# A change to a kernel

A Trainium2 kernel in raw Bass. Each change is traced through the code before it is run; then its result is given, and at the end why.

## The inputs

From the reference program:

~~~python
D_MODEL = 1024
BATCH = 1
SEQ = 256
DEPTH = 1
DEC_BATCH = 8
DEC_SEQ = 4
PAST_LEN = 2048
PAGE_SIZE = 128
HEAD_DIM = 64
ROPE_DIM = HEAD_DIM // 4
ROPE_THETA = 500000.0
SWA_Q_HEADS = 8
SWA_KV_HEADS = 2
SWA_WINDOW = 128
DIL_PAIRS = ((128, 1), (512, 4), (2048, 16))
DIL_KV_HEADS = 4
DIL_Q_HEADS = DIL_KV_HEADS * len(DIL_PAIRS)
DIL_MAX_WINDOW = 2048
MEM_TOKENS = 256
MEM_HEADS = 4
N_BRANCHES = 3
N_EXPERTS = 32
TOP_K = 4
D_FF = D_MODEL
SWIGLU_LIMIT = 7.0
SWIGLU_ALPHA = 1.702
BLOCK = 128
MOE_BLOCK = 128
RMS_EPS = 1e-5
IN_SPLITS = (SWA_Q_HEADS * HEAD_DIM, SWA_KV_HEADS * HEAD_DIM, SWA_KV_HEADS * HEAD_DIM,
             DIL_Q_HEADS * HEAD_DIM, DIL_KV_HEADS * HEAD_DIM, DIL_KV_HEADS * HEAD_DIM,
             MEM_HEADS * HEAD_DIM, N_BRANCHES * D_MODEL)
IN_WIDTH = sum(IN_SPLITS)
kernel_name = 'hybrid_swa_dilated_mem_moe_step'
_drawn_inputs = setup_inputs
def setup_inputs(seed: int = 0) -> dict:
    key = jax.random.key(seed)
    ks = jax.random.split(key, 26)
    f32 = jnp.float32
    def nrm(k, shape, scale):
        return jax.random.normal(k, shape, f32) * scale
    def gain(k, shape):
        return 1.0 + 0.05 * jax.random.normal(k, shape, f32)
    d = D_MODEL
    la = min(SWA_WINDOW, PAST_LEN)
    lb = min(DIL_MAX_WINDOW, PAST_LEN)
    kva = (DEPTH, DEC_BATCH, la, SWA_KV_HEADS, HEAD_DIM)
    kvb = (DEPTH, DEC_BATCH, lb, DIL_KV_HEADS, HEAD_DIM)
    kvm = (DEPTH, DEC_BATCH, MEM_TOKENS, MEM_HEADS, HEAD_DIM)
    wa = SWA_Q_HEADS * HEAD_DIM
    wb = DIL_KV_HEADS * HEAD_DIM
    wc = MEM_HEADS * HEAD_DIM
    return {
        'x_prompt': nrm(ks[0], (BATCH, SEQ, d), 1.0),
        'x_sample': nrm(ks[1], (DEC_BATCH, DEC_SEQ, d), 1.0),
        'cache_swa_k': nrm(ks[2], kva, 1.0),
        'cache_swa_v': nrm(ks[3], kva, 1.0),
        'cache_dil_k': nrm(ks[4], kvb, 1.0),
        'cache_dil_v': nrm(ks[5], kvb, 1.0),
        'cache_mem_k': nrm(ks[6], kvm, 1.0),
        'cache_mem_v': nrm(ks[7], kvm, 1.0),
        'mem_prompt': nrm(ks[8], (BATCH, MEM_TOKENS, d), 1.0),
        'norm_attn': gain(ks[9], (DEPTH, d)),
        'norm_mem': gain(ks[10], (DEPTH, d)),
        'w_in': nrm(ks[11], (DEPTH, d, IN_WIDTH), d ** -0.5),
        'w_mem_kv': nrm(ks[12], (DEPTH, d, 2 * wc), d ** -0.5),
        'sinks': nrm(ks[13], (DEPTH, SWA_Q_HEADS), 0.5),
        'w_br_a': nrm(ks[14], (DEPTH, wa, d), wa ** -0.5),
        'w_br_b': nrm(ks[15], (DEPTH, wb, d), wb ** -0.5),
        'w_br_c': nrm(ks[16], (DEPTH, wc, d), wc ** -0.5),
        'w_out': nrm(ks[17], (DEPTH, d, d), d ** -0.5),
        'norm_ffn': gain(ks[18], (DEPTH, d)),
        'w_router': nrm(ks[19], (DEPTH, d, N_EXPERTS), d ** -0.5),
        'b_router': nrm(ks[20], (DEPTH, N_EXPERTS), 0.01),
        'w_gate_up': nrm(ks[21], (DEPTH, N_EXPERTS, d, 2 * D_FF), d ** -0.5),
        'b_gate_up': nrm(ks[22], (DEPTH, N_EXPERTS, 2 * D_FF), 0.01),
        'w_down': nrm(ks[23], (DEPTH, N_EXPERTS, D_FF, d), D_FF ** -0.5),
        'b_down': nrm(ks[24], (DEPTH, N_EXPERTS, d), 0.01),
        'norm_final': gain(ks[25], (d,)),
    }
def setup_inputs(seed=0):
    import zlib
    import numpy as np
    out = dict(_drawn_inputs(seed))
    spreads = {}
    factors = {'sinks': 8.0, 'b_gate_up': 8.0, 'b_down': 8.0}
    for name, (base, spread) in spreads.items():
        noise = np.random.default_rng([zlib.crc32(name.encode()), seed]).standard_normal(out[name].shape)
        drawn = base * np.exp(spread * noise) if base else spread * noise
        out[name] = jnp.asarray(drawn.astype(out[name].dtype))
    for name, factor in factors.items():
        out[name] = (out[name] * factor).astype(out[name].dtype)
    return out
~~~

## The kernel

This version passes the check below. Parts that the changes do not touch are left out, as marked.

~~~python
from contextlib import ExitStack
import numpy as np
import concourse.bass as bass
from concourse import mybir
F32 = mybir.dt.float32
BF16 = mybir.dt.bfloat16
I32 = mybir.dt.int32
U32 = mybir.dt.uint32
ALU = mybir.AluOpType
ACT = mybir.ActivationFunctionType
AX = mybir.AxisListType
P = 128
D = 1024
KC = D // P
SEQ = 256
NB_S, NQ_S = 8, 4
NS = NB_S * NQ_S
# ... lines 18 to 22 left out
TT = SEQ + NS
# ... lines 24 to 28 left out
NOV = (TT * TOPK) // BT
# ... lines 30 to 60 left out
    before = new_i <= i[:, None]
# ... lines 62 to 91 left out
def lay_params(gain_rows, sinks, b_router, w_router):
    return np.ascontiguousarray(np.concatenate([
        gain_rows.reshape(3, KC, P).transpose(2, 0, 1).reshape(P, 3 * KC),
# ... lines 95 to 97 left out
        w_router.reshape(KC, P, NE).transpose(1, 0, 2).reshape(P, KC * NE),
        gain_rows[2].reshape(4, P, 2).transpose(1, 0, 2).reshape(P, KC)], 1), dtype=np.float32)
NPARAM = 3 * KC + 8 + 2 + NE + KC * NE + KC
CONST_AT = constants()[1]
NCONST = sum(n for _, n in CONST_AT.values())
def build(nc, d):
    es = ExitStack()
    with es:
# ... lines 106 to 109 left out
        SLOT = 2048
        ring = sb("ring", 12 * SLOT)
        cst = sb("cst", NCONST)
        x_tok = sb("x_tok", 3 * D)
        h_tok = sb("h_tok", 3 * D)
        hT = sb("hT", KC * TT)
        late = sb("late", 3 * 768 + 3 * TT + 2 * LM + 2 * 1024)
# ... lines 117 to 119 left out
        qT = sb("qT", 12 * TT)
        kT = late[:, 2304:2304 + 3 * TT]
# ... lines 122 to 130 left out
        wblk = [ring[:, i * 2 * SLOT:(i + 1) * 2 * SLOT].rearrange("p (k n) -> p k n", n=512) for i in (0, 1)]
# ... lines 132 to 142 left out
        gT = gate_area[:, 0:24 * TT].rearrange("p (m t) -> p m t", t=TT)
        mem_tok = gate_area[:, 0:2 * D].rearrange("p (t n) -> p t n", n=D)
        memT = gate_area[:, 2 * D:4 * D].rearrange("p (k t) -> p k t", t=2 * P)
# ... lines 146 to 149 left out
        x_v = x_tok.rearrange("p (t n) -> p t n", n=D)
        h_v = h_tok.rearrange("p (t n) -> p t n", n=D)
        oT = h_tok[:, 0:8 * TT].rearrange("p (k t) -> p k t", t=TT)
        hT_v = hT.rearrange("p (k t) -> p k t", t=TT)
        kv = kv_tok.rearrange("p (t n) -> p t n", n=768)
        mkv = mkv_tok.rearrange("p (t n) -> p t n", n=512)
        qT_v = qT.rearrange("p (c t) -> p c t", t=TT)
        kT_v = kT.rearrange("p (c t) -> p c t", t=TT)
# ... lines 158 to 160 left out
        gain_v = params[:, 0:24].rearrange("p (g k) -> p g k", k=KC)
# ... lines 162 to 164 left out
        wrt_v = params[:, 34 + NE:34 + NE + KC * NE].rearrange("p (k e) -> p k e", e=NE)
        gain_pair = params[:, NPARAM - KC:NPARAM]
        bias_raw = [pT[:, 512 * i:512 * (i + 1)] for i in (0, 1)]
        bias_gu = mkv_tok[:, 0:1024].bitcast(BF16)
        b_dn = hT[0:NE, 0:D]
        gateT = hT[0:NE, D:D + TT]
        selT = cring[:, 4552:4552 + TT]
# ... lines 172 to 186 left out
        ps = es.enter_context(nc.psum_tensor("ps", [P, 8 * 512], F32))
        def bank(i, n=1):
            return ps[:, i * 512:(i + n) * 512]
        names = """x0_in x1_in x2_in mem_in id_in cst_in params_in tail_self wblk0_in wblk1_in kc0_in kc1_in
        out_dma copy_dma v_self zeros sumsq root rstd ssum_ready hn_v hn_done tr_done tr_evicted proj_done
        proj_evicted rope_done gate_done gate_evicted gates_ready
# ... lines 193 to 196 left out
        sel_ready gath_done xg_evicted xt_done xt_ready gu_done g_ready sig_ready act_ready at_done at_evicted
        y_done y_evicted gu_used d_used selb_ready
        gain_in selg_ready selt_done selt_evicted sc_done sc_added fin_done x2_split g2_in x2_sums last_in""".split()
        S = {n: sem(n) for n in names}
        NSLOT = 7
# ... lines 202 to 205 left out
        def wblk_ready(eng, i):
            eng.wait_ge(S[f"wblk{i % 2}_in"], 16 * sum(wblk_dmas[i % 2:i + 1:2]))
        def wait_wblk_used(eng, i):
            if i <= W_MEM:
                eng.wait_ge(S["proj_done"], min(3 * i + 3, 17))
            elif i in W_GATE:
                eng.wait_ge(S["gate_done"], 4 * (i - 5))
# ... lines 213 to 217 left out
        NU = len(units)
        C_HEADS = (0, 2, 1, 3)
        def unit_shape(u):
            t, br, _ = units[u]
# ... lines 222 to 244 left out
        TR_H, TR_Q = 10, 13
# ... lines 246 to 253 left out
        assert len(tr_groups) == TR_H + TR_Q
        def tr_bank(g):
            return bank(6 + g % 2) if g < TR_H else bank(g % 2)
        def tr_view(g):
            pieces, dst, _ = tr_groups[g]
# ... lines 259 to 282 left out
        def sc_bank(n, t):
            if isinstance(n, int) and n < NPAIR:
                return (6, 4, 6)[t]
            return (0, 2, 6)[t]
        def selt_bank(n):
            return 6 if isinstance(n, int) and n == NPAIR else 4
# ... lines 289 to 321 left out
        lT = area(2432, 384)
        r_cnt = area(2214, 4)
        g_final = area(2400, D)
        pair_buf = [late[:, 0:2 * SLOT]] + [ring[:, 2 * SLOT * i:2 * SLOT * (i + 1)] for i in (0, 1, 4, 5, 2, 3)]
        stream = [("g", 0, k) for k in range(4)]
        for e in range(1, NE):
            stream += [("g", e, k) for k in range(4)] + [("d", e - 1, j) for j in range(2)]
        stream += [("d", NE - 1, j) for j in range(2)]
        place = {piece: i for i, piece in enumerate(stream)}
        LAST = stream[-1]
        def pair_at(kind, b, k):
            if isinstance(b, int):
                i = place[(kind, b, k)]
                return i % NSLOT, 16 * (i // NSLOT + 1)
            i = k if kind == "g" else 4 + k
            fixed = len(range(i, len(stream), NSLOT))
            return i, 16 * (b + (fixed - NE + 1))
# ... lines 339 to 350 stand in the diff
            pieces, at = kt_group(cslot[b % 2], gi)
            n = len(pieces) * P
            copy(kTs2[b % 2][:, at:at + n], kt_bank(g)[:, 0:n]).then_inc(S[done], 1)
        @block.sync
        def _(sp):
            sp.dma_start(x_v[:, 0, :], d["x_prompt"][0, 0:P, :]).then_inc(S["x0_in"], 16)
            sp.dma_start(x_v[:, 1, :], d["x_prompt"][0, P:SEQ, :]).then_inc(S["x1_in"], 16)
            sp.dma_start(x_v[0:NS, 2, :], d["x_sample"].rearrange("b i n -> (b i) n")).then_inc(S["x2_in"], 16)
            sp.dma_start(ident, d["consts"][:, 0:P]).then_inc(S["id_in"], 16)
            sp.dma_start(params, d["params"]).then_inc(S["params_in"], 16)
            w_in = d["w_in"][0].rearrange("(k p) n -> p k n", p=P)
            w_out = d["w_out"][0].rearrange("(k p) n -> p k n", p=P)
            def load_wblk(i):
                dst, s = wblk[i % 2], S[f"wblk{i % 2}_in"]
                if i >= 2:
                    wait_wblk_used(sp, i - 2)
                if i in W_QKV:
                    a, b = qkv_cols[i]
                    sp.dma_start(dst[:, :, 0:b - a], w_in[:, :, a:b]).then_inc(s, 16)
                elif i == W_MEM:
                    sp.dma_start(dst, d["w_mem_kv"][0].rearrange("(k p) n -> p k n", p=P)).then_inc(s, 16)
                elif i in W_GATE:
                    a = GATE0 + 512 * (i - 6)
                    sp.dma_start(dst, w_in[:, :, a:a + 512]).then_inc(s, 16)
                elif i in W_BR:
# ... lines 376 to 382 left out
            def copy_cache():
                if copies:
                    x, b = copies.pop(0)
                    n = (LB - NQ_S) * 256
                    src = d[f"cache_dil_{x}"][0, b].rearrange("r h n -> (r h n)")[NQ_S * 256:]
                    dst = d[f"dil_{x}_s"][0, b].rearrange("r h n -> (r h n)")[0:n]
                    sp.dma_start(dst.rearrange("(a n) -> a n", a=64), src.rearrange("(a n) -> a n", a=64)) \
                        .then_inc(S["copy_dma"], 16)
            def load_cache(i):
# ... lines 392 to 396 left out
                else:
# ... lines 398 to 400 left out
                    elif b == 2:
                        sp.wait_ge(S["s_scores_done"], 1)
                    elif b == 3:
# ... lines 404 to 414 left out
            def store_new_kv():
                sp.wait_ge(S["proj_evicted"], 17)
# ... lines 417 to 426 left out
                                    kv[0:NS, 2, a:b]).then_inc(S["out_dma"], 16)
                    outs += 2
                for x, a in (("k", 0), ("v", 256)):
                    sp.dma_start(d[f"mem_{x}_p"][0, 0].rearrange("(t p) h n -> p t (h n)", p=P),
                                    mkv[:, :, a:a + 256]).then_inc(S["out_dma"], 16)
                    outs += 1
                assert 16 * outs == KV_OUT
            load_wblk(0)
            sp.dma_start(cst[:, P:], d["consts"][:, P:]).then_inc(S["cst_in"], 16)
            for i in range(1, 9):
                load_wblk(i)
                if i >= 2:
                    copy_cache()
            sp.wait_ge(S["tr_evicted"], TR_H + TR_Q)
            load_cache(0)
            load_cache(1)
# ... lines 443 to 454 stand in the diff
                dst = d[f"swa_{x}_s"][0].rearrange("b r h n -> b (r h n)")[:, 0:n]
                sp.dma_start(dst.rearrange("b (a n) -> b a n", a=16), src.rearrange("b (a n) -> b a n", a=16)) \
                    .then_inc(S["copy_dma"], 16)
            for i in range(2, 12):
                load_cache(i)
            load_wblk(12)
            for i in range(12, 16):
                load_cache(i)
            load_wblk(13)
            def load_pair(i):
                kind, e, k = stream[i]
                dst, done = pair_buf[i % NSLOT], pair_in[i % NSLOT]
                if kind == "g":
                    src = d["w_gate_up"][0, e, 256 * k:256 * (k + 1), :].rearrange("(p c) n -> p (c n)", c=2)
                else:
                    src = d["w_down"][0, e, 512 * k:512 * (k + 1), :].rearrange("(p c) n -> p (c n)", c=4)
# ... lines 471 to 475 left out
            def wait_pair_used(i):
                kind, e, k = stream[i]
                if kind == "g":
                    sp.wait_ge(S["gu_used"], 8 * e + 2 * k + 2)
                elif k == 0:
# ... lines 481 to 488 left out
            while copies:
                copy_cache()
# ... lines 491 to 499 left out
            def load_dyn(kind, k, b, e):
# ... lines 501 to 504 left out
                i, _ = pair_at(kind, b, k)
# ... lines 506 to 534 left out
        def _(pool):
# ... lines 536 to 542 left out
            def split_bias(c):
                raw = bias_raw[c % 2]
                dst = bias_gu[:, 512 * c:512 * c + 512]
# ... lines 546 to 557 left out
            pool.wait_ge(S["pv_done"], NU)
# ... lines 559 to 568 left out
            pool.dma_start(g_final, d["norm_final"].unsqueeze(0).to_broadcast([P, D])).then_inc(S["gain_in"], 16)
# ... lines 570 to 575 left out
        def _(act_e):
# ... lines 577 to 589 left out
            def scale_rows(src, dst, rows, n):
                act_e.activation(dst, src, ACT.Copy, scale=norm_st[0:rows, 16 + n:17 + n]).then_inc(S["hn_done"], 1)
            act_e.wait_ge(S["rstd"], 1)
            scale_rows(x_v[:, 1, :], h_v[:, 1, :], P, 1)
            for n in range(5):
                for t in range(3):
# ... lines 596 to 606 left out
                    elif n == 1:
# ... lines 608 to 610 left out
                    elif n == 2:
                        ins = act_e.activation(q[:, 768:1280], pb, ACT.Copy, scale=QSCALE)
                    elif n == 3:
# ... lines 614 to 617 left out
                    ins.then_inc(S["proj_evicted"], 1)
                if n == 0:
                    act_e.wait_ge(S["mem_in"], 16)
                    for t in range(2):
                        sumsq_and_scale(mem_tok[:, t, :], None, P, 3 + t,
                                        memT.rearrange("p k t -> p (k t)")[:, t * D:(t + 1) * D])
# ... lines 624 to 628 left out
            for t in range(2):
                act_e.wait_ge(S["proj_done"], 16 + t)
                act_e.activation(mkv[:, t, :], bank(3 + t), ACT.Copy).then_inc(S["proj_evicted"], 1)
            gate_n = [0]
            def evict_gate():
                m = gate_n[0]
                gate_n[0] += 1
                act_e.wait_ge(S["gate_done"], m + 1)
                act_e.activation(gT[:, m, :], bank(gate_bank(m))[:, 0:TT], ACT.Copy).then_inc(S["gate_evicted"], 1)
# ... lines 638 to 665 left out
            def evict_o(u):
# ... lines 667 to 673 left out
                elif br == "b":
# ... lines 675 to 680 left out
                ins.then_inc(S["o_evicted"], 1)
            def window_queries(b):
                for r in range(2):
                    h = slice(64 * r, 64 * r + 64)
                    ins = act_e.activation(qw[h, r, :, 28:32], qT_v[h, :, SEQ + 4 * b:SEQ + 4 * b + 4], ACT.Copy)
                ins.then_inc(S["qw_ready"], 1)
            for _ in range(GATES_FIRST):
                evict_gate()
            exps(0)
            act_e.wait_ge(S["zeros"], 1)
            for r in range(2):
                h = slice(64 * r, 64 * r + 64)
                act_e.activation(qn[h, r, :, :], qT_v[h, :, SEQ:TT], ACT.Copy)
            window_queries(0)
            for u in range(NU):
                if u + 1 < NU:
# ... lines 697 to 702 stand in the diff
                    act_e.wait_ge(S["s_scores_b"], b - 1)
                    window_queries(b - 1)
                for gi in range(5):
                    g = 5 * b + gi
                    if g % 2 == 0:
                        continue
                    evict_kt(act_e, b, gi, lambda o, i: act_e.activation(o, i, ACT.Copy), "kta_evicted")
            act_e.wait_ge(S["s_scores_b"], NB_S - 1)
            window_queries(NB_S - 1)
            evict_gate()
            act_e.wait_ge(S["s_stat"], 1)
            act_e.activation(PR_B, PR_B, ACT.Exp, bias=s_st[:, 0:1], accum_out=s_st[:, 4:5])
            for v in range(2):
                act_e.activation(PR_A[:, v, :], PR_A[:, v, :], ACT.Exp, bias=s_st[:, 2 + v:3 + v],
                                 accum_out=s_st[:, 6 + v:7 + v])
            act_e.activation(s_st[:, 8:10], s_st[:, 8:10], ACT.Exp)
            act_e.activation(PR_C, SC_C, ACT.Exp, bias=s_st[:, 1:2], accum_out=s_st[:, 5:6]).then_inc(S["s_exp"], 1)
            evict_gate()
            evict_gate()
            for g in (0, 2, 3):
# ... lines 723 to 729 left out
                if g == 0:
                    evict_gate()
            for _ in GATES_IN_VALUES:
                evict_gate()
            act_e.wait_ge(S["s_tok_done"], 1)
            act_e.activation(o_tok[:, P:2 * P], bank(5)[:, 0:P], ACT.Copy).then_inc(S["s_tokb_evicted"], 1)
            act_e.wait_ge(S["gate_evicted"], 24)
# ... lines 737 to 757 left out
            def evict_rows(b):
                act_e.wait_ge(S["gath_done"], b + 1)
# ... lines 760 to 774 left out
            def evict_selt(n):
                act_e.wait_ge(S["selt_done"], n + 1)
                if not isinstance(n, int) or n >= 1:
                    act_e.wait_ge(S["sc_done"], 3 * n)
                    act_e.activation(selT, bank(selt_bank(n))[:, 0:TT], ACT.Copy).then_inc(S["selt_evicted"], 1)
                else:
                    act_e.activation(gateT, bank(4)[0:NE, 0:TT], ACT.Copy).then_inc(S["selt_evicted"], 1)
# ... lines 782 to 824 left out
        def _(pe):
            def transposes(g):
                pieces, _, _ = tr_groups[g]
# ... lines 828 to 834 left out
            def k_group(t, k):
                if t < 2:
                    return dict(start=(k == 0), stop=(k == KC - 1))
                return dict(start=(k < 4), stop=(k >= KC - 4))
            pe.wait_ge(S["id_in"], 16)
            for g in range(6):
                pe.wait_ge(*((S["hn_v"], 1), (S["hn_done"], 1), (S["hn_v"], 2))[g // 2])
# ... lines 842 to 844 left out
            for n in range(5):
                wblk_ready(pe, n)
                pe.wait_ge(S["tr_evicted"], 6)
                a, b = qkv_cols[n]
                for t in range(3):
                    if (n, t) == (2, 2):
                        for g in range(6, TR_H):
                            pe.wait_ge(S["hn_done"], g // 2 - 1)
                            pe.wait_ge(S["tr_evicted"], g - 1)
                            transposes(g)
                    if n >= 2:
                        pe.wait_ge(S["proj_evicted"], 3 * (n - 2) + t + 1)
                    for k in range(KC):
                        ins = pe.matmul(bank((n % 2) * 3 + t)[k_rows(t, k), 0:b - a],
                                        hT_v[:, k, TOK0[t]:TOK0[t] + NTOK[t]], wblk[n % 2][:, k, 0:b - a],
                                        **k_group(t, k))
                    ins.then_inc(S["proj_done"], 1)
            wblk_ready(pe, W_MEM)
            pe.wait_ge(S["tr_evicted"], TR_H)
            for t in range(2):
                pe.wait_ge(S["proj_evicted"], 10 + t)
                for k in range(KC):
                    ins = pe.matmul(bank(3 + t), memT[:, k, t * P:(t + 1) * P], wblk[1][:, k, :],
                                    start=(k == 0), stop=(k == KC - 1))
                ins.then_inc(S["proj_done"], 1)
            gate_n = [0]
            def gate_tile():
                m = gate_n[0]
                gate_n[0] += 1
                blk = 6 + m // 4
                if m % 4 == 0:
                    wblk_ready(pe, blk)
# ... lines 877 to 889 stand in the diff
                else:
                    pe.wait_ge(S["proj_evicted"], 17)
# ... lines 892 to 897 stand in the diff
                out = unit_psum(u)
                tok = slice(TOK0[t], TOK0[t] + P)
                k0 = 0
                if u >= 2:
                    pe.wait_ge(S["exp_done"], u - 1)
                for j in range(n):
                    if br == "a":
                        r, chunk, keys = h, j, kT_v[64 * h:64 * h + 64, 0, k0:k0 + nk]
                    elif br == "b":
                        r, chunk = h % 2, 4 + 2 * j + h // 2
                        keys = kT_v[64 * r:64 * r + 64, 1 + h // 2, k0:k0 + nk]
                    else:
                        hh = C_HEADS[j]
                        r, chunk = hh % 2, 10 + hh // 2
                        keys = mkT_v[64 * r:64 * r + 64, hh // 2, :]
                    ins = pe.matmul(out[:, j, :], qT_v[64 * r:64 * r + 64, chunk, tok], keys, start=True, stop=True)
# ... lines 914 to 925 left out
            def values(u):
# ... lines 927 to 931 left out
                else:
                    pe.wait_ge(S["gate_evicted"], GATES_FIRST)
# ... lines 934 to 940 left out
                                            mkv[:, c, 256 + hh * 64:320 + hh * 64], pv[:, c, j * P:(j + 1) * P],
                                            start=(c == 0), stop=(c == nc_ - 1))
                else:
                    r = 64 * h if br == "a" else 64 * (h % 2)
                    v0 = (384 if br == "a" else 512) + 64 * h
                    m = 512 if br == "a" else P
                    for c in range(nc_):
                        ins = pe.matmul(bank(6)[r:r + 64, 0:m], kv[:, c, v0:v0 + 64], pv[:, c, 0:m],
                                        start=(c == 0), stop=(c == nc_ - 1))
                ins.then_inc(S["pv_done"], 1)
            pe.wait_ge(S["tr_evicted"], TR_H + TR_Q)
            scores(0)
            scores(1)
            for u in range(NU):
                if u + 1 < NU:
                    gate_tile()
# ... lines 957 to 962 stand in the diff
            def k_transposes(b):
                pe.wait_ge(S[f"kc{b % 2}_in"], 96 * (b // 2 + 1))
                for gi in range(5):
                    g = 5 * b + gi
                    if g >= 3:
                        pe.wait_ge(S["ktv_evicted" if (g - 3) % 2 == 0 else "kta_evicted"], (g - 3) // 2 + 1)
                    pieces, _ = kt_group(cslot[b % 2], gi)
                    for j, src in enumerate(pieces):
                        ins = pe.transpose(kt_bank(g)[:, j * P:(j + 1) * P], src, ident)
                    ins.then_inc(S["kt_done"], 1)
            k_transposes(0)
            for b in range(NB_S):
                if b + 1 < NB_S:
                    k_transposes(b + 1)
                kTs = kTs2[b % 2]
                done = 5 * (b + 1)
# ... lines 979 to 983 left out
                def add(out, lhs, rhs, start):
                    return pe.matmul(out, lhs, rhs, start=start, stop=last, skip_group_check=True)
                for part in range(5):
                    for h in range(4):
# ... lines 988 to 993 left out
                        elif part == 1:
                            add(SP[row, 512:896], q[:, 8 + m, win], kb[:, 512:896], first)
                        elif part == 2:
                            add(SP[row, 896:1024], q[:, 8 + m, win],
                                kb[:, 0:512].rearrange("p (a s) -> p a s", s=16)[:, :, 0:4], False)
                        elif part == 3:
# ... lines 1000 to 1008 left out
            for g in range(3):
                for h in range(4):
                    m, r = h // 2, h % 2
                    pe.matmul(SP[32 * h:32 * h + 32, 1152 + NS * g:1152 + NS * (g + 1)], qn[:, r, 4 + 2 * g + m, :],
                              kT_v[:, 1 + m, SEQ:TT], start=False, stop=True, skip_group_check=True)
            for v in range(2):
                for j in range(4):
                    ins = pe.matmul(SC_A[32 * j:32 * j + 32, v, LA:NSM_A], qn[:, v, j, :], kT_v[:, 0, SEQ:TT],
                                    start=False, stop=True, skip_group_check=True)
            ins.then_inc(S["s_scores_done"], 1)
            gate_tile()
            gate_tile()
            gate_tile()
# ... lines 1022 to 1024 left out
            for g in range(3):
                if g == 2:
                    gate_tile()
# ... lines 1028 to 1036 left out
            pe.wait_ge(S["gate_evicted"], 19)
            for b in range(NB_S):
# ... lines 1039 to 1042 left out
                for r in range(NKR):
                    c = r % 3
                    pe.matmul(OP_BC[32 * c:32 * c + 32, cols], pT_s[:, r, two], cache_b(s)[:, r, :],
                              start=(r < 3), stop=(r >= 4), skip_group_check=True)
                    if r in (2, 5):
                        n = r // 3
                        pe.matmul(OP_BC[96:128, cols], pT_s[:, 9 + n, two], cache_c(s)[:, n, :],
                                  start=(n == 0), stop=(n == 1), skip_group_check=True)
                for v in range(2):
                    c = 2 * (b % 2) + v
                    ins = pe.matmul(OP_A[32 * c:32 * c + 32, (b // 2) * P:(b // 2 + 1) * P], pT_s[:, 7 + v, two],
                                    cache_a(s), start=True, stop=True, skip_group_check=True)
                ins.then_inc(S["s_pv_done"], 1)
                if b in GATES_IN_VALUES:
                    gate_tile()
            assert gate_n[0] == 24
            pe.wait_ge(S["osel_ready"], 1)
            for b in range(NB_S):
                pe.wait_ge(S["s_ob_ready"], b // 2 + 1)
                for n in range(4):
                    pe.matmul(bank(5)[32 * n:32 * n + 32, 0:P], osel[:, 4 + n // 2, b // 2, :],
                              o_bc[:, 256 * b + P * (n % 2):256 * b + P * (n % 2 + 1)],
                              start=(b == 0), stop=(b == NB_S - 1 and n >= 2), skip_group_check=True)
            for h in range(4):
                n = h // 2
                ins = pe.matmul(bank(5)[32 * n:32 * n + 32, 64 * (h % 2):64 * (h % 2) + 64], pT_n[:, 0, 32 * h:32 * h + 32],
                                kv[0:NS, 2, 512 + 64 * h:576 + 64 * h], start=False, stop=True, skip_group_check=True)
            ins.then_inc(S["s_tok_done"], 1)
            pe.wait_ge(S["s_ob_ready"], 5)
            for g in range(4):
                for j in range(4):
                    pe.matmul(bank(4)[32 * j:32 * j + 32, 0:P], osel[:, j, g, :], o_a[:, P * g:P * (g + 1)],
                              start=(g == 0), stop=False, skip_group_check=True)
            for v in range(2):
                for j in range(4):
                    ins = pe.matmul(bank(4)[32 * j:32 * j + 32, 64 * v:64 * v + 64], pT_n[:, 1 + v, 32 * j:32 * j + 32],
                                    kv[0:NS, 2, 384 + 64 * v:448 + 64 * v], start=False, stop=True, skip_group_check=True)
# ... lines 1080 to 1085 left out
            for dt in range(8):
                blk = 12 + dt // 4
                if dt % 4 == 0:
                    wblk_ready(pe, blk)
                if dt >= 2:
                    pe.wait_ge(S["merged"], dt - 1)
                for br, ks in enumerate((range(0, 4), range(4, 6), range(6, 8))):
                    for k in ks:
                        ins = pe.matmul(bank(3 * (dt % 2) + br)[:, 0:TT],
                                        wblk[blk % 2][:, k, (dt % 4) * P:(dt % 4 + 1) * P], oT[:, k, :],
                                        start=(k == ks[0]), stop=(k == ks[-1]))
                ins.then_inc(S["br_done"], 1)
            wout_bank = {2: (6, 7), 0: (0, 1), 1: (2, 3)}
            def wout(t, n, ks):
                for k in ks:
                    ins = pe.matmul(bank(wout_bank[t][n])[k_rows(t, k), :], hT_v[:, k, TOK0[t]:TOK0[t] + NTOK[t]],
                                    wo[n][:, k, :], **k_group(t, k))
                if ks[-1] == KC - 1:
# ... lines 1104 to 1114 left out
            def router(i):
                tok = slice(TOK0[ORDER[i]], TOK0[ORDER[i]] + NTOK[ORDER[i]])
                pe.wait_ge(S["xtr_evicted"], 2 * i + 2)
                for k in range(KC):
# ... lines 1119 to 1132 left out
            def gather_rows(t):
                n = NTOK[t]
                for h in range(2):
                    ins = pe.matmul(bank(6)[64 * h:64 * h + 64, :], sel[0:n, t, :], h_v[0:n, t, h * 512:(h + 1) * 512],
                                    start=(t == ORDER[0]), stop=(t == ORDER[2]), skip_group_check=True)
                return ins
            for n in range(2):
                pe.wait_ge(S[f"wo{n}_in"], 16)
                for k in range(KC - 1):
# ... lines 1142 to 1164 left out
            wout(1, 1, range(4, 5))
            router_sum(1)
            wout(1, 1, range(5, 8))
            pe.wait_ge(S["mask_ready"], 2)
            rank(2, (), True)
            rank(0, (2,), True).then_inc(S["rank_done"], 1)
            rank(1, (2, 0), False)
            x2_transposes(2, 1)
            router(2)
            router_sum(2)
            pe.wait_ge(S["sel0_ready"], 1)
            pe.wait_ge(S["hn_done"], 4)
            pe.wait_ge(S["rt_evicted"], 3)
            gather_rows(2)
            pe.wait_ge(S["hn_done"], 5)
            gather_rows(0)
# ... lines 1181 to 1193 stand in the diff
                    pe.wait_ge(S["xg_evicted"], b)
                for t in range(3):
                    n = NTOK[t]
                    for h in range(2):
                        ins = pe.matmul(bank(6)[64 * h:64 * h + 64, :], sel[0:n, t, :],
                                        h_v[0:n, t, h * 512:(h + 1) * 512], start=(t == 0), stop=(t == 2),
                                        skip_group_check=True)
                ins.then_inc(S["gath_done"], 1)
            def x_transposes(b):
                pe.wait_ge(S["xg_evicted"], b + 1)
                if not isinstance(b, int) or b >= 1:
                    pe.wait_ge(S["xt_ready"], b)
                for q in range(4):
                    rows = xg_sb[:, 256 * (q // 2):256 * (q // 2) + 256].rearrange("p (f c) -> p c f", c=2)[:, q % 2, :]
                    ins = pe.transpose(bank(7)[:, q * P:(q + 1) * P], rows, ident)
                ins.then_inc(S["xt_done"], 1)
            def sel_transposes(n):
                pe.wait_ge(S["selg_ready"], n + 1)
                if not isinstance(n, int) or n >= 1:
                    pe.wait_ge(S["sc_added"], 3 * n)
                for t in range(3):
                    r, tok = NTOK[t], slice(TOK0[t], TOK0[t] + NTOK[t])
                    if isinstance(n, int) and n == 0:
# ... lines 1217 to 1220 left out
            def scatter(n, t):
                first = isinstance(n, int) and n == 0
                if t == 0:
                    pe.wait_ge(S["selt_evicted"], n + 1)
                    if first:
                        pe.wait_ge(S["bdn_in"], 16)
                        pe.wait_ge(S["ov_evicted"], 1)
                    else:
                        pe.wait_ge(S["y_evicted"], 4 * n - 1)
                        pe.wait_ge(S["sc_added"], 3 * n)
                elif t == 2 and sc_bank(n, 2) == sc_bank(n, 0):
                    pe.wait_ge(S["sc_added"], 3 * n + 1)
                r, tok = NTOK[t], slice(TOK0[t], TOK0[t] + NTOK[t])
                for h in range(2):
                    if t == 0 and h == 1 and not first:
                        pe.wait_ge(S["y_evicted"], 4 * n)
                    out = bank(sc_bank(n, t) + h)[0:r, :] if t < 2 else bank(sc_bank(n, t))[NS * h:NS * h + NS, :]
                    ins = pe.matmul(out, gateT[:, tok] if first else selT[:, tok],
# ... lines 1239 to 1249 stand in the diff
                    for u in range(2):
                        for h in range(2):
# ... lines 1252 to 1270 stand in the diff
                    pe.wait_ge(S["at_evicted"], b)
                for q in range(4):
                    ins = pe.transpose(bank(4)[:, q * P:(q + 1) * P],
                                       act.rearrange("p (f c) -> p c f", c=4)[:, q, :], ident)
                ins.then_inc(S["at_done"], 1)
            def down(b, j0, j1):
                if j0 == 0:
                    if not isinstance(b, int) or b >= 1:
                        pe.wait_ge(S["y_evicted"], 2 * b)
                    pe.wait_ge(S["at_evicted"], b + 1)
                for j in range(j0, j1):
                    slot, landed = pair_at("d", b, j // 2)
                    if j % 2 == 0:
                        pe.wait_ge(pair_in[slot], landed)
                    elif isinstance(b, int) and ("d", b, j // 2) == LAST:
                        pe.wait_ge(S["last_in"], 16)
                    for kk in (2 * j, 2 * j + 1):
                        for h in range(2):
                            a = (j % 2) * SLOT + (kk % 2) * D + h * 512
                            ins = pe.matmul(bank(5)[64 * h:64 * h + 64, :],
                                            aTe[:, kk % 4, (kk // 4) * 64:(kk // 4) * 64 + 64],
                                            pair_buf[slot][:, a:a + 512], start=(kk == 0), stop=(kk == KC - 1),
                                            skip_group_check=True)
# ... lines 1294 to 1302 stand in the diff
            pe.wait_ge(S["nov_ready"], 1)
            pe.matmul(bank(5)[:, 0:NE], r_novT[0:NE, :], const("tri", NE)[:, 0:NE], start=True, stop=True)
            pe.matmul(bank(5)[:, NE:2 * NE], r_novT[0:NE, :], const("tri_incl", NE)[:, 0:NE],
                      start=True, stop=True).then_inc(S["ov_done"], 1)
            for b in range(1, NE):
                gate_up(b, 2 * (b % 2), expert_hot(b))
                if b % 2 == 1:
                    pe.wait_ge(S["sc_added"], 3 * (b // 2) + 2)
                a_transposes(b - 1)
                if b + 1 < NE:
                    if b % 2 == 1:
                        pe.wait_ge(S["sc_added"], 3 * (b // 2) + 3)
                    gather(b + 1)
                down(b - 1, 0, 2)
                if b + 1 < NE:
                    x_transposes(b + 1)
                down(b - 1, 2, 4)
# ... lines 1320 to 1328 left out
            with pe.If(n_pair > NPAIR):
                with pe.Fori(NPAIR, NBLK // 2, NGRP // 2) as g:
                    with pe.If(g < n_pair):
                        for j in range(NGRP):
# ... lines 1333 to 1335 left out
                            x_transposes(b)
# ... lines 1337 to 1345 left out
        def _(v):
# ... lines 1347 to 1356 left out
            def inverse_roots(a, b, n_root):
# ... lines 1358 to 1360 left out
                link(v.scalar_tensor_tensor(tmp, ss, D * EPS, inv, ALU.add, ALU.mult))
                link(v.tensor_tensor(tmp, tmp, inv, ALU.mult))
                link(v.tensor_scalar(tmp, tmp, -0.5 * D ** 0.5, 1.5 * D ** 0.5, ALU.mult, ALU.add))
# ... lines 1364 to 1369 left out
            link(v.memset(norm_st[:, 6:7], D * EPS))
# ... lines 1371 to 1393 left out
            for n in range(5):
# ... lines 1395 to 1399 left out
                if n >= 2:
                    v.wait_ge(S["proj_evicted"], 3 * (n - 2) + 3)
# ... lines 1402 to 1410 left out
            for t in range(3):
                v.wait_ge(S["proj_evicted"], 12 + t + 1)
# ... lines 1413 to 1426 left out
                    signal(v.tensor_tensor(x2, T[2], T[3], ALU.add), "rope_done")
            for n in range(TR_Q):
                evict_tr(TR_H + n, TR_H + n)
            def unit_stats(u):
# ... lines 1431 to 1444 left out
                elif br == "b":
# ... lines 1446 to 1466 left out
            for u in range(NU):
                if u + 1 < NU:
# ... lines 1469 to 1513 left out
            v.tensor_copy(oT[:, :, SEQ:TT], bank(6)[:, 0:256].rearrange("p (c t) -> p c t", t=NS)) \
                .then_inc(S["s_o_evicted"], 1)
            for dt in range(8):
                v.wait_ge(S["br_done"], dt + 1)
                v.wait_ge(S["gates_ready"], dt + 1)
                for br in range(3):
                    ins = v.tensor_tensor(gT[:, 8 * br + dt, :], gT[:, 8 * br + dt, :],
                                          bank(3 * (dt % 2) + br)[:, 0:TT], ALU.mult)
# ... lines 1522 to 1527 left out
            link(v.memset(lT[:, TT:3 * P], 0.0))
# ... lines 1529 to 1587 left out
            evict_x2(2, 1)
            rstd_tile(2)
            choose(2)
            v.wait_ge(S["rank_done"], 2)
            v.wait_ge(S["mask_ready"], 3)
            link(v.scalar_tensor_tensor(r_loc[:, 1, :], bank(1)[:, NE:2 * NE], 1.0, r_mask[:, 1, :], ALU.add, ALU.mult))
            v.tensor_tensor(sel[:, 1, :], const("iota_slot"), r_loc[:, 1, 0:1].to_broadcast([P, BT]), ALU.is_equal) \
                .then_inc(S["sel_ready"], 1)
            def select(b):
                if b >= 1:
                    v.wait_ge(S["gath_done"], b)
                v.tensor_tensor(sel, const("iota_slot").unsqueeze(1).to_broadcast([P, 3, BT]),
                                r_loc[:, :, b:b + 1].to_broadcast([P, 3, BT]), ALU.is_equal).then_inc(S["sel_ready"], 1)
            gain_x = gain_pair.rearrange("p (h q) -> p q h", h=2).unsqueeze(3).to_broadcast([P, 4, 2, BT])
            xps = bank(7)[:, :].rearrange("p (q h s) -> p q h s", q=4, h=2)
            xTe4 = xTe.rearrange("p q (h s) -> p q h s", h=2)
            def evict_x(b):
# ... lines 1605 to 1611 stand in the diff
                wait_own(v.tensor_scalar(u_clip, bank(gu0 + 1), LIMIT, -LIMIT, ALU.min, ALU.max))
                v.wait_ge(S["g_ready"], b + 1)
                wait_own(v.scalar_tensor_tensor(u_clip, u_clip, 1.0, g_min, ALU.add, ALU.mult))
                v.wait_ge(S["sig_ready"], b + 1)
                if not isinstance(b, int) or b >= 1:
                    v.wait_ge(S["at_done"], b)
                v.tensor_tensor(act, u_clip, g_sig, ALU.mult).then_inc(S["act_ready"], 1)
            evict_x(0)
            select(1)
            cnt = r_cnt[0:NE, 0:1]
            v.wait_ge(S["cnt_done"], 1)
            link(v.tensor_copy(cnt, bank(4)[0:NE, 128:129]))
            nov = r_cnt[0:NE, 1:2]
            link(v.tensor_scalar(nov, cnt, float(BT), None, ALU.is_gt))
            for m in range(2, (TT + BT - 1) // BT):
                link(v.tensor_scalar(r_cnt[0:NE, 2:3], cnt, float(BT * m), None, ALU.is_gt))
                link(v.tensor_tensor(nov, nov, r_cnt[0:NE, 2:3], ALU.add))
# ... lines 1629 to 1685 left out
            def add_rows(n):
                for t in range(3):
                    v.wait_ge(S["sc_done"], 3 * n + (t + 1))
                    if not isinstance(n, int) or n >= 1:
                        v.wait_ge(S["sc_added"], 3 * n - (2 - t))
                    elif t == 2:
# ... lines 1692 to 1709 left out
            def v_overflow(b, pair, odd):
# ... lines 1711 to 1715 left out
                v.wait_ge(S["gath_done"], b)
# ... lines 1717 to 1719 left out
                v.tensor_tensor(sel, const("iota_slot").unsqueeze(1).to_broadcast([P, 3, BT]),
                                vt.unsqueeze(2).to_broadcast([P, 3, BT]), ALU.is_equal).then_inc(S["sel_ready"], 1)
# ... lines 1722 to 1754 left out
            for t in range(3):
# ... lines 1756 to 1764 left out
                tail_link(v.scalar_tensor_tensor(tmp, ss, D * EPS, inv, ALU.add, ALU.mult))
                tail_link(v.tensor_tensor(tmp, tmp, inv, ALU.mult))
                tail_link(v.tensor_scalar(tmp, tmp, -0.5 * D ** 0.5, 1.5 * D ** 0.5, ALU.mult, ALU.add))
# ... lines 1768 to 1773 left out
_OUTS = [('y_p', (1, SEQ, D)), ('y_s', (NB_S, NQ_S, D)),
# ... lines 1775 to 1779 left out
def kernel(**inputs):
# ... lines 1781 to 1788 left out
    packed = lay_params(np.stack([inputs[n].reshape(D) for n in ("norm_attn", "norm_mem", "norm_ffn")]),
# ... lines 1790 to 1792 left out
    table, _ = constants()
# ... lines 1794 to 1799 left out
    return tuple(r.results[0]["out_" + name] for name, _ in _OUTS)
~~~

## The check

Each version is built for the chip and then run in the instruction-level simulator with its race detector on. The run must end, and the outputs must be finite and agree with the reference within bounds. A version can fail by a data race, a semaphore race, a deadlock, NaN or inf, wrong values, a read of memory that it has not written, or a refusal by the build. The simulator fills memory that was never written with NaN and refuses most reads of bytes that still belong to an earlier tile.

## Change 1, to the kernel above

~~~diff
--- before.py
+++ after.py
@@ -339,12 +339,12 @@
         KV_OUT = 16 * 10
         NPAIR = NE // 2
         COUNT_AT = 8
-        GATES_FIRST = 4
+        GATES_FIRST = 3
         GATES_IN_VALUES = (1, 3, 5)
         def kt_bank(g):
             return bank(4 + g % 3)
         def gate_bank(m):
-            return 6 if m in (1, 3, 18) else 7
+            return 6 if m in (1, 18) else 7
         def evict_kt(eng, b, gi, copy, done):
             g = 5 * b + gi
             eng.wait_ge(S["kt_done"], g + 1)
@@ -443,12 +443,12 @@
             store_new_kv()
             copy_cache()
             copy_cache()
+            copy_cache()
             for i in (9, 10):
                 load_wblk(i)
                 copy_cache()
                 copy_cache()
             load_wblk(11)
-            copy_cache()
             for x in "kv":
                 n = (LA - NQ_S) * 128
                 src = d[f"cache_swa_{x}"][0].rearrange("b r h n -> b (r h n)")[:, NQ_S * 128:]
@@ -697,6 +697,8 @@
                     exps(u + 1)
                     evict_gate()
                 evict_pt(u)
+                if u + 1 == NU:
+                    evict_gate()
                 evict_o(u)
             for b in range(NB_S):
                 if b >= 2:
@@ -877,13 +879,14 @@
                 same = [n for n in range(m) if gate_bank(n) == gate_bank(m)]
                 if same:
                     pe.wait_ge(S["gate_evicted"], same[-1] + 1)
-                for k in range(KC):
-                    ins = pe.matmul(bank(gate_bank(m))[:, 0:TT], wblk[blk % 2][:, k, (m % 4) * P:(m % 4 + 1) * P],
+                gate_products(m, range(KC))
+            def gate_products(m, ks):
+                for k in ks:
+                    ins = pe.matmul(bank(gate_bank(m))[:, 0:TT], wblk[(6 + m // 4) % 2][:, k, (m % 4) * P:(m % 4 + 1) * P],
                                     hT_v[:, k, :], start=(k == 0), stop=(k == KC - 1))
-                ins.then_inc(S["gate_done"], 1)
-            for _ in range(GATES_FIRST):
-                gate_tile()
-            for n in range(TR_Q):
+                if ks[-1] == KC - 1:
+                    ins.then_inc(S["gate_done"], 1)
+            def q_transposes(n):
                 g = TR_H + n
                 if n < 12:
                     pe.wait_ge(S["rope_done"], 2 * (n // 4) + 2)
@@ -892,6 +895,16 @@
                 if n >= 2:
                     pe.wait_ge(S["tr_evicted"], g - 1)
                 transposes(g)
+            wblk_ready(pe, 6)
+            q_transposes(0)
+            q_transposes(1)
+            for m in range(GATES_FIRST):
+                for k in range(0, KC, 2):
+                    gate_products(m, (k, k + 1))
+                    n = 2 + 4 * m + k // 2
+                    if n < TR_Q:
+                        q_transposes(n)
+            gate_n[0] = GATES_FIRST
             def scores(u):
                 t, br, h = units[u]
                 n, nk = unit_shape(u)
@@ -957,6 +970,15 @@
                 p_transposes(u)
                 if u + 2 < NU:
                     scores(u + 2)
+                elif u + 2 == NU:
+                    split = gate_n[0]
+                    gate_n[0] += 1
+                    if split % 4 == 0:
+                        wblk_ready(pe, 6 + split // 4)
+                    pe.wait_ge(S["gate_evicted"], split)
+                    gate_products(split, range(KC // 2))
+                else:
+                    gate_products(split, range(KC // 2, KC))
                 values(u)
             pe.wait_ge(S["o_evicted"], NU)
             pe.wait_ge(S["exp_done"], NU)
@@ -1181,13 +1203,13 @@
             pe.wait_ge(S["mask_ready"], 3)
             pe.matmul(bank(1)[:, NE:2 * NE], const("tri"), r_mask[:, 1, :], start=False, stop=True) \
                 .then_inc(S["rank_done"], 1)
-            pe.wait_ge(S["hn_done"], 6)
-            pe.wait_ge(S["sel_ready"], 1)
-            gather_rows(1).then_inc(S["gath_done"], 1)
             for t in range(3):
                 ins = pe.matmul(bank(4)[0:NE, 128:129], r_mask[:, t, :], const("ones")[:, 0:1],
                                 start=(t == 0), stop=(t == 2))
             ins.then_inc(S["cnt_done"], 1)
+            pe.wait_ge(S["hn_done"], 6)
+            pe.wait_ge(S["sel_ready"], 1)
+            gather_rows(1).then_inc(S["gath_done"], 1)
             def gather(b):
                 pe.wait_ge(S["sel_ready"], b + 1)
                 if not isinstance(b, int) or b >= 1:
@@ -1239,11 +1261,25 @@
                                     b_dn[:, 512 * h:512 * h + 512] if first else y2[h], start=True, stop=True,
                                     skip_group_check=True)
                 ins.then_inc(S["sc_done"], 1)
+            def gate_up_bias(gu0, one_hot, start):
+                for u in range(2):
+                    for h in range(2):
+                        ins = pe.matmul(bank(gu0 + u)[64 * h:64 * h + 64, :], one_hot,
+                                        bias_gu[0:96, u * D + h * 512:u * D + (h + 1) * 512], start=start, stop=False,
+                                        skip_group_check=True)
+                return ins
             def gate_up(b, gu0, one_hot):
+                fixed = isinstance(b, int)
+                if fixed and b >= 1:
+                    if b >= 2:
+                        pe.wait_ge(S["act_ready"], b - 1)
+                    gate_up_bias(gu0, one_hot, True)
                 pe.wait_ge(S["xt_ready"], b + 1)
-                if not isinstance(b, int) or b >= 2:
+                if not fixed:
                     pe.wait_ge(S["act_ready"], b - 1)
                 for k in range(KC):
+                    if k == KC - 1 and not fixed:
+                        gate_up_bias(gu0, one_hot, False)
                     slot, landed = pair_at("g", b, k // 2)
                     if k % 2 == 0:
                         pe.wait_ge(pair_in[slot], landed)
@@ -1252,19 +1288,14 @@
                             a = (k % 2) * SLOT + u * D + h * 512
                             ins = pe.matmul(bank(gu0 + u)[64 * h:64 * h + 64, :],
                                             xTe[:, k % 4, (k // 4) * 64:(k // 4) * 64 + 64], pair_buf[slot][:, a:a + 512],
-                                            start=(k == 0), stop=False, skip_group_check=True)
+                                            start=(k == 0 and not fixed), stop=(k == KC - 1),
+                                            skip_group_check=True)
                     ins.then_inc(S["gu_used"], 1)
                     if isinstance(b, int) and b % 2 == 1:
                         if k == 0:
                             sel_transposes(b // 2)
                         elif k in (2, 4, 6):
                             scatter(b // 2, k // 2 - 1)
-                for u in range(2):
-                    for h in range(2):
-                        ins = pe.matmul(bank(gu0 + u)[64 * h:64 * h + 64, :], one_hot,
-                                        bias_gu[0:96, u * D + h * 512:u * D + (h + 1) * 512], start=False, stop=True,
-                                        skip_group_check=True)
-                ins.then_inc(S["gu_done"], 1)
             def a_transposes(b):
                 pe.wait_ge(S["act_ready"], b + 1)
                 if not isinstance(b, int) or b >= 1:
@@ -1294,9 +1325,10 @@
                     ins.then_inc(S["d_used" if j < 3 else "y_done"], 1)
             def expert_hot(b):
                 return e_hot[:, b, :]
-            x_transposes(0)
             pe.wait_ge(S["bias_split"], 20)
             pe.wait_ge(S["ehot_ready"], 1)
+            gate_up_bias(0, expert_hot(0), True)
+            x_transposes(0)
             gate_up(0, 0, expert_hot(0))
             gather(1)
             x_transposes(1)
@@ -1605,7 +1637,7 @@
                 v.wait_ge(S["xt_done"], b + 1)
                 v.tensor_tensor(xTe4, xps, gain_x, ALU.mult).then_inc(S["xt_ready"], 1)
             def activate(b, gu0, wait_own):
-                v.wait_ge(S["gu_done"], b + 1)
+                v.wait_ge(S["gu_used"], 8 * b + 8)
                 v.tensor_scalar(g_min, bank(gu0), LIMIT, None, ALU.min).then_inc(S["g_ready"], 1)
                 if not isinstance(b, int) or b >= 1:
                     v.wait_ge(S["act_ready"], b)
~~~

### Trace

1. The hunks, in order.
 - `GATES_FIRST` 4→3; `gate_bank(3)` moves from bank 6 to bank 7.
 - SP: one `copy_cache()` moves ahead of `load_wblk(9)`; `copy_dma` count unchanged.
 - ACT: an added `evict_gate()` at `u + 1 == NU`, reading a gate bank and raising `gate_evicted`.
 - PE: `gate_products(m, ks)` and `q_transposes(n)` split out of the old code; the first gate tiles interleave with the 13 transposes (banks 7, 6, and 0/1).
 - PE: one gate tile split over the last two units.
 - PE: the count matmul (bank 4, `cnt_done`) moves ahead of `gather_rows(1)` (bank 6).
 - PE: bias matmuls open the gate/up group for fixed blocks (banks 0-3); `gu_done` goes; DVE waits on `gu_used` instead.
 - PE: `gate_up_bias(0, ...)` now precedes `x_transposes(0)`.

2. Copy hunk. Before: two, then two per block for 9 and 10, then one. After: three, then two per block. Seven calls each way, with the same `copies.pop(0)` order and the same increments. This closes.

3. First gates, by hand. `gate_bank` gives tile 0 → 7, tile 1 → 6, tile 2 → 7. The new loop runs:
 - m=0: products k=0,1; `q_transposes(2)`; ... k=6,7 raises `gate_done` to 1; `q_transposes(5)`.
 - m=1, bank 6: `q_transposes(6)` to `q_transposes(9)` between the products; `gate_done` 2.
 - m=2, bank 7: k=0 has `start=(k == 0)` and overwrites columns 0:TT; n=10, 11, 12, then n=13, skipped since it is not below 13.
 All 13 transposes are issued. `wblk_ready(pe, 6)` covers tiles 0-2, all in block 6.

4. Accumulation across the interleave: transposes 10..22 use `bank(g % 2)`, banks 0 and 1; gates use 7 and 6. PSUM clears by bank, so the transposes do not disturb an open gate group. Banks 6 and 7 as transpose banks were used only for g < 10, and PE waits `tr_evicted` >= `TR_H` before the memory projection. This part closes.

5. Does anything hold tile 2 until tile 0 has left bank 7? The reader is ACT: `act_e.wait_ge(S["gate_done"], m + 1)` then `act_e.activation(gT[:, m, :], bank(gate_bank(m))[:, 0:TT], ...)`, raising `gate_evicted`. The old path went through `gate_tile()`, whose `same` list for m=2 was `[0]`, giving `pe.wait_ge(S["gate_evicted"], 1)`. That wait stays in `gate_tile`, but the new loop calls `gate_products` directly and sets `gate_n[0] = GATES_FIRST` afterwards. `gate_products` contains no wait.

6. Could a wait in `q_transposes` order it indirectly? It has three.
 - `rope_done`, up to 6, comes from DVE rotation work gated by `proj_evicted` up to 15.
 - `proj_evicted` >= 17, only for n=12, reached after tile 2 has begun; ACT raises 16 and 17 before its gate evictions anyway.
 - `tr_evicted` >= g-1 comes from the DVE loop `for n in range(TR_Q): evict_tr(TR_H + n, TR_H + n)`.
 None of the printed producers follows ACT's tile-0 eviction. The bodies of `transposes` and `evict_tr` are left out; the printed lines show no `gate_evicted` wait before tile 2. ACT's read of bank 7 and PE's overwrite therefore have no order. The Trainium skill's PSUM page says TensorE writing and ScalarE reading one bank and quadrant at once collide, with no arbitration, and asks for a semaphore guard per bank. Tile 1's matmuls make the overlap unlikely in time, but that is delay and not order.

7. Tile 3 onward: `gate_tile` for m=3 finds `same = [0, 2]` and waits `gate_evicted` >= 3. `values` waits `gate_evicted` >= 3 before bank 6, which covers tile 1. These close.

8. Split tile. With three heads of gates before the units, and one gate per `u` with `u + 1 < NU`, `split` is 3 + NU - 1. ACT evicts 3 first, then NU - 1 in the loop, then the added one, so the total matches the old 4 + NU - 1. At `u + 2 == NU`, PE waits `gate_evicted` >= `split`: that last eviction is ACT's at the same u, whose `exps(u + 1)` needs scores issued one unit earlier. No cycle there. ACT's added eviction sits after `evict_pt(NU-1)`; PE issues `p_transposes(NU-1)`, then the second half, then `values`. So the increment it waits for does not depend on `evict_o`. The final half alone raises `gate_done`, since only its `ks[-1]` is 7. What else uses bank 7 between the halves rests on left-out `unit_psum` and `p_transposes` lines.

9. Count matmul. It reads `r_mask` for three tiles after `mask_ready` >= 3, and writes `bank(4)[0:NE, 128:129]`. The earlier wait on `sel_ready` no longer precedes it. Bank 4's previous reader lies in left-out lines, so this stays open and carries no verdict. `cnt_done` still precedes DVE's read of the count.

10. Bias first. For b=0, banks 0 and 1: DVE's read of `bank(1)[:, NE:2 * NE]` is linked before the select that raises `sel_ready`, and PE waits `sel_ready` >= 1 before `gather_rows(1)`. That orders bank 1. `bias_split` and `ehot_ready` are waited ahead of the new call. For b>=2, `act_ready` >= b-1 precedes reuse of the pair of banks last used by block b-2. Row halves 0-63 and 64-127 lie in different quadrants, so each half's `start=True` clears its own bits; products then run with `start=False` and k=7 closes.

11. Dynamic blocks: k=0 starts, the bias enters before k=7 with `start=False`, k=7 stops. `S["gu_used"]` rises once per k, eight per block, so `8 * b + 8` names the last product of block b; PE matmuls complete in program order, as the Trainium skill's TensorE page states. Bias is already in by then on both paths. `gu_done` has no remaining printed waiter.

12. Weighing. The counts balance, no deadlock cycle appears, and the reordered bias gives the same sum. The fault met first is tile 2 overwriting bank 7 without waiting for tile 0's eviction, a missing order on every schedule even if the timing usually spares the data. The bank 4 move is only an unseen possibility. The forecast is that the race detector reports an unordered ACT read and PE write on PSUM bank 7.

Verdict before the run: it fails with a data race (chance of passing: 14 in 100).

### Result

The version failed with a data race.

~~~text
PsumBankConflict: PSUM bank conflict (core 0): PE WRITE(ps) and the earlier Activation READ(ps) both use PSUM bank 1, partitions 0-31, and nothing orders them: the earlier instruction is Activation instruction #36 and engine PE is only synchronized with Activation instructions through #35.
Prior Instruction I-1076 : ACT Activation wait:S[proj_done]>=14 out=[dt.float32@cring_set+2816:[[4864, 128], [1, 256]]] in=[dt.float32@ps_set+512:[[4096, 128], [1, 256]], 0, 0.125, 0] func=ActivationFunctionType.Copy  update:S[proj_evicted]++1
Current Instruction I-2107 :  PE Matmult wait:S[rope_done]>=2 out=[dt.float32@ps_set+512:[[4096, 128], [1, 128]]] in=[dt.float32@cst_set:[[3381, 128], [1, 128]], dt.float32@cring_set+512:[[4864, 128], [1, 128]]] start_tensor_calc=True stop_tensor_calc=True is_transpose=True tile_size=(128, 128) tile_position=(0, 0) 
~~~

## Trying a fix

ACT instruction #36 waits `proj_done` >= 14 and copies 256 scaled columns out of bank 1: that is n=4, t=1, whose copy raises `proj_evicted` to 14. The PE transpose into bank 1 waits only `rope_done` >= 2, likely `q_transposes(1)`, g=11. DVE starts that tile's rotation at `proj_evicted` >= 13, so PE knows only the bank 0 copy, through #35. Formerly `gate_tile` for m=2 waited `gate_evicted` >= 1 before any of these transposes, and ACT raises that after every projection copy. Hoisting `q_transposes(1)` ahead of the tiles lost it. A repair can supply count 14 before this transpose; waiting there keeps the interleave. The same lost wait leaves tile 2 unordered against tile 0's read of bank 7, as step 5 found, so that wait is restored too.

~~~diff
--- before.py
+++ after.py
@@ -898,6 +898,9 @@
             wblk_ready(pe, 6)
             q_transposes(0)
+            pe.wait_ge(S["proj_evicted"], 14)
             q_transposes(1)
             for m in range(GATES_FIRST):
+                if m >= 2:
+                    pe.wait_ge(S["gate_evicted"], m - 1)
                 for k in range(0, KC, 2):
                     gate_products(m, (k, k + 1))
~~~

Count 14 is raised by the very ACT copy that the message names, and `gate_evicted` >= 1 follows tile 0's read of bank 7. Neither can deadlock: PE has issued all projections before the first wait, and tile 0 is complete before the second. No counts change. The remaining risk is a second fault behind this one, in left-out users of bank 7 during the split tile, of bank 4 under the moved count, or of banks 0 to 3 under the early bias. Chance of passing: 77 in 100.

The patched version passed the check.

The patched version passed; it was not run on a chip. The patch cures the reported race, and `m - 1` equals 1 at the only tile that meets `m >= 2`, exactly the count that bank 7 needs. It undoes no part of the change. The bank 7 wait was not tested alone, so that second race rests on the printed lines. They show no further place to mend.

## Why change 1 failed

The rule comes from the message and the Trainium skill's PSUM page: a TensorE write and a ScalarE read of one bank and quadrant need semaphore order. That page says such an overlap raises an error and gives wrong data, so a chip is exposed too. Before the change, tile 2's wait in `gate_tile` on ACT, an in-order engine, protected these transposes indirectly. The memory projection's own wait reaches only `proj_evicted` 11.

The trace in hindsight. The forecast of a data race was right, but the reported pair is another than the one forecast. Steps 5 and 6 decided the forecast: bank 7, tile 2 over tile 0. From the printed lines that is likely a second race; it was not run alone, and the patched version adds the wait for it. Step 12 is false: "The fault met first is tile 2 overwriting bank 7" and "reports an unordered ACT read and PE write on PSUM bank 7"; the pair met first is on bank 1. Step 4 named banks 0 and 1 but did not check their last projection reads. Step 5 found the lost wait that had also protected bank 1. Steps 8 and 9 left doubts on unprinted lines; the patched version keeps those changes, so the simulator accepts them.

To carry over. When work moves ahead of a wait on an in-order producer, list every PSUM bank and every other buffer that the wait protected indirectly, and compute for each moved access which count of that producer its remaining waits imply.
